# A change to a kernel

A Trainium2 kernel in raw Bass. Each change is traced through the code before it is run; then its result is given, and at the end why.

## The inputs

From the reference program:

~~~python
D_MODEL = 1024
BATCH = 1
SEQ = 512
DEPTH = 1
HEAD_DIM = 64
ATTN_WIDTH = D_MODEL // 2
N_ATTN_HEADS = ATTN_WIDTH // HEAD_DIM
N_KV_HEADS = 2
KV_WIDTH = N_KV_HEADS * HEAD_DIM
WINDOW = 128
BLOCK = 128
ROPE_THETA = 500000.0
ROTARY_DIM = HEAD_DIM // 4
POOL_WINDOWS = (2, 4, 8, 16)
N_POOL_GROUPS = len(POOL_WINDOWS)
POOL_WIDTH = D_MODEL // 2
POOL_GROUP_WIDTH = POOL_WIDTH // N_POOL_GROUPS
MIX_WIDTH = ATTN_WIDTH + POOL_WIDTH
IN_WIDTH = ATTN_WIDTH + 2 * KV_WIDTH + POOL_WIDTH
D_FF = 2816
EPS = 1e-6
DEPTH_2 = 2
CHUNK = 64
ROPE_THETA_2 = 10000.0
A_Q_HEADS = (D_MODEL // 2) // HEAD_DIM
A_KV_HEADS = A_Q_HEADS // 4
A_WINDOW = 128
A_PREV_CHUNKS = A_WINDOW // CHUNK
B_KEY_DIM = 128
B_VAL_DIM = 128
B_HEADS = (D_MODEL // 2) // B_VAL_DIM
B_BLOCK = 32
C_HEADS = D_MODEL // HEAD_DIM
C_PREV_CHUNKS = 8
REL_CLIP = 128
CONV_WIDTH = 3
A_Q_DIM = A_Q_HEADS * HEAD_DIM
A_KV_DIM = A_KV_HEADS * HEAD_DIM
B_QK_DIM = B_HEADS * B_KEY_DIM
B_V_DIM = B_HEADS * B_VAL_DIM
def setup_inputs(seed=0):
    out = dict(first_inputs(seed))
    for name, value in second_inputs(seed + 1).items():
        if name != "x":
            out[name + "_2"] = value
    return out
def setup_inputs(seed=0):
    import zlib
    import numpy as np
    out = dict(_drawn_inputs(seed))
    spreads = {}
    factors = {'sink_logits': 64.0, 'even_sinks_2': 64.0, 'hgrn_norm_w_2': 7.749, 'ffn_conv_b_2': 3.335}
    for name, (base, spread) in spreads.items():
        noise = np.random.default_rng([zlib.crc32(name.encode()), seed]).standard_normal(out[name].shape)
        drawn = base * np.exp(spread * noise) if base else spread * noise
        out[name] = jnp.asarray(drawn.astype(out[name].dtype))
    for name, factor in factors.items():
        out[name] = (out[name] * factor).astype(out[name].dtype)
    return out
~~~

## The kernel

This version passes the check below. Parts that the changes do not touch are left out, as marked.

~~~python
import concourse.bass as bass
import numpy as np
from concourse import mybir
from contextlib import ExitStack
F32 = mybir.dt.float32
F32R = mybir.dt.float32r
U32 = mybir.dt.uint32
U16 = mybir.dt.uint16
ALU = mybir.AluOpType
ACT = mybir.ActivationFunctionType
P = 128
T = 512
# ... lines 13 to 15 left out
KF = F // P
# ... lines 17 to 31 left out
SEVEN = ("up1", "up2", "up3", "up4")
PLAIN = 6
QUAD = KD // 2 * P
XQ = KD // 2 * HALF
# ... lines 36 to 48 left out
    def __init__(self, name, kind, pairs, groups, evac, first=0, lead=0):
        self.name, self.kind, self.pairs, self.groups, self.evac = name, kind, pairs, groups, evac
# ... lines 51 to 69 left out
    _s.q0, _s.g0, _s.p0 = _q, _g, _p
# ... lines 71 to 108 left out
def wait(eng, sem, count):
    if not isinstance(count, int) or count > 0:
        eng.wait_ge(sem, count)
# ... lines 112 to 117 left out
def repeat(eng, n, body, first=0, last=0):
# ... lines 119 to 130 left out
def build(nc, x_t, vecs, weights, mixer_consts, pool_tab, small_consts, pool_w, sinks, rel_bias, out_t, scratch, skew, stop=None):
# ... lines 132 to 134 left out
    with ExitStack() as ctx:
        base = nc.sbuf_base
        place = [(base + 31) // 32 * 32]
        ROOM = T * 4
# ... lines 139 to 155 left out
        gate = new("gate", T)
        gated = new("gated", T)
        up = new("up", T)
        prod = new("prod", T)
        shifted = new("shifted", T + 2)
# ... lines 161 to 163 left out
        rstd = new("rstd", T)
# ... lines 165 to 188 left out
        xq = at("xq", [P, 14 * XQ], F32R, act_at + 32 * ROOM)
        xq32 = at("xq32", [P, 14 * XQ], F32, act_at + 32 * ROOM)
# ... lines 191 to 220 left out
        bank = lambda b, n=1: ps[:, b * T:(b + n) * T]
# ... lines 222 to 244 left out
        pair_done = sem("pair_done")
        evacuated = sem("evacuated")
        gate_ready = sem("gate_ready")
        gated_ready = sem("gated_ready")
        prod_ready = sem("prod_ready")
        prod_hi = sem("prod_hi")
        act_ready = sem("act_ready")
        u_ready = sem("u_ready")
        conv_a = sem("conv_a")
        conv_b = sem("conv_b")
# ... lines 255 to 335 left out
        xq_sum, xq_hi_ready, xq_ready = sem("xq_sum"), sem("xq_hi_ready"), sem("xq_ready")
        seven_done = sem("seven_done")
# ... lines 338 to 407 left out
        def part_col(u, part=0, hh=0, n=1):
# ... lines 409 to 477 left out
        def slot_dve(eng, i, link, between=lambda: None):
# ... lines 479 to 563 left out
        def grouped_col(u, part=0, hh=0, n=1):
# ... lines 565 to 775 left out
        def hgrn_act(eng, g):
# ... lines 777 to 797 left out
            if 0 <= hd < 4 and e == 7:
                eng.wait_ge(hg_tp, 2 * hd + 1)
                eng.activation(chunk(hf, hd), bank(O_BANK), ACT.Copy).then_inc(hg_tb, 1)
            if 0 <= hd < 4 and e == 13:
                eng.wait_ge(hg_tp, 2 * hd + 2)
                eng.activation(chunk(hv, hd), bank(O_BANK), ACT.Copy).then_inc(hg_ta, 1)
# ... lines 804 to 814 left out
            if 0 <= hd < 4 and e == 15:
                eng.wait_ge(hg_gated, hd + 1)
                eng.activation(chunk(mix_hi, 4 + hd), chunk(hg, hd), ACT.Copy).then_inc(mix_hi_ready, 1)
        def hgrn_begin_dve(eng, link):
# ... lines 819 to 822 left out
            eng.tensor_tensor(lb_m[:, 4:8], lb1, lb_s[:, 0:4], ALU.subtract).then_inc(lb_ready, 1)
# ... lines 824 to 827 left out
        def hgrn_dve(eng, g, link):
# ... lines 829 to 849 left out
            if g == 57:
                eng.wait_ge(hg_cum, 1)
                cum = hc[:, :].rearrange("p (b l) -> p b l", l=HGRN_BLOCK)
                eng.tensor_tensor(hf.rearrange("p (b l) -> p b l", l=HGRN_BLOCK),
                                  cum[:, :, HGRN_BLOCK - 1:HGRN_BLOCK].to_broadcast([P, 4 * NHB, HGRN_BLOCK]), cum,
                                  ALU.subtract).then_inc(hg_diff, 1)
# ... lines 856 to 910 left out
        def wait_act(eng, sem, count):
            if not isinstance(count, int):
                count = eng.to_reg(count)
                eng.wait_ge(vec_landed, 16)
            wait(eng, sem, count)
# ... lines 916 to 927 left out
        def tail_product(m, hf):
            return (gate, gated, prod, up)[m % 4] if hf else (gate, gated, prod)[m % 3]
# ... lines 930 to 945 left out
        def last_part(t, q, part):
            n = LAST_TILES[1] * P // 2
            return t[:, q % 2 * PAIR + part * n:q % 2 * PAIR + (part + 1) * n]
# ... lines 949 to 955 left out
        def own_act(f):
            return chunk(act32, (16 + f) % KF)
# ... lines 958 to 961 left out
        def quad(t, n, count=1):
            return t[:, n * QUAD:(n + count) * QUAD]
        def xq_hi_at(n, count=1):
            return slice(n * XQ, (n + count) * XQ)
        def xq_lo_at(n, count=1):
            return slice((7 + n) * XQ, (7 + n + count) * XQ)
        def seven_index(st, f):
            return SEVEN.index(st.name) * (KF - PLAIN) + f - PLAIN
# ... lines 970 to 979 stand in the diff
        def first_piece(t, j):
            w = KD * P // X_LOADS
            return t[:, 0:PAIR].rearrange("p (a k) -> p a k", a=2)[:, :, j * w:(j + 1) * w]
        @block.sync
        def _(sp):
            for st in stages:
                src = weights[st.name]
                def load(i, s, st=st, src=src):
                    per = 2 if st.kind == "in" else 4
                    slot = (st.q0 + s) % 2
                    wait(sp, lo_rounded, st.q0 + s - 1 + per * i)
# ... lines 991 to 1023 left out
                elif st.name in OUT:
# ... lines 1025 to 1058 left out
        def _(pe):
# ... lines 1060 to 1108 left out
            def last_tile_pe(st):
                n, q = DOWNS.index(st.name), st.q0 + 2 * KD - 2
                b = 2 * ((st.g0 + KD - 1) % 2)
                for hf in range(2):
                    for f in range(KF):
# ... lines 1114 to 1125 left out
                        if hf == 1 and f == LAST_TILES[0] - 1:
                            last.then_inc(pair_done, 1)
                        if f == KF - 1:
                            last.then_inc(pair_done if hf else a_done, 1)
# ... lines 1130 to 1144 left out
            def second_pass_pe(st, ready, counted, turn):
                low, base = KD // 2, halves_up_to(st) - KD
                for hf in range(2):
                    for m in range(KD):
# ... lines 1149 to 1167 left out
                        last.then_inc(a_done if hf == 0 else pair_done if j == low - 1 else part_done, 1)
# ... lines 1169 to 1183 left out
            def first_pair_pe(st):
# ... lines 1185 to 1188 left out
                for hf in range(2):
                    for k in range(KD):
# ... lines 1191 to 1200 left out
                        for j in range(2):
# ... lines 1202 to 1209 left out
                            if hf == 1 and k == KD - 1:
                                if j:
                                    last.then_inc(pair_done, 1)
# ... lines 1213 to 1224 left out
            def values_pe(st):
# ... lines 1226 to 1243 left out
                last.then_inc(pair_done, 1)
                for pair in range(1, 4):
# ... lines 1246 to 1248 left out
                    for at_, (kk, n) in enumerate(order):
# ... lines 1250 to 1261 left out
                        if pair % 2 and kk == 3:
                            if n == NB - 1:
                                last.then_inc(pair_done, 1)
# ... lines 1265 to 1270 left out
                    if pair == 2:
                        last.then_inc(pair_done, 1)
# ... lines 1273 to 1282 left out
            def stream_pe(pe, st):
                values_pe(st)
                for g in range(st.lead + 1, IN3_STEPS + 1):
# ... lines 1286 to 1291 left out
                    elif k == 0:
# ... lines 1293 to 1296 left out
                    if k == KD - 1:
                        last.then_inc(pair_done if j % 2 else part_done, 1)
                    if g in SLOTS:
                        slot_pe(pe, SLOTS[g])
            def split_pe(pe, st):
                for g in range(1, KD * KD // 2 + 1):
# ... lines 1303 to 1312 left out
                    if t == 2 * KD - 1:
                        last.then_inc(pair_done, 1)
                    elif end:
# ... lines 1316 to 1319 left out
            def seven_pe(st, f):
# ... lines 1321 to 1326 left out
                    at_ = [slice(c * QUAD + k * P, c * QUAD + (k + 1) * P) for k in range(KD // 2)]
                    return [(w_sum_hi[:, a], w_sum_lo[:, a]) for a in at_]
                def quarter(own, blocks, c, start):
                    for k in range(KD // 2):
                        x_hi = xq[:, c * XQ + k * HALF:c * XQ + (k + 1) * HALF]
                        x_lo = xq[:, (7 + c) * XQ + k * HALF:(7 + c) * XQ + (k + 1) * HALF]
                        last = product(own, *blocks[k], x_hi, x_lo, start and k == 0, k == KD // 2 - 1, more=not start)
# ... lines 1334 to 1343 stand in the diff
                quarter(rb, of_pair(8), 1, True).then_inc(seven_done, 1)
                pe.wait_ge(seven_kept, 3 * n + 2)
                pe.wait_ge(w_sum_lo_ready, 3 * n + 2)
                quarter(ra, of_sum(1), 5, False).then_inc(seven_done, 1)
                pe.wait_ge(seven_kept, 3 * n + 3)
# ... lines 1349 to 1354 stand in the diff
                own = {2: TURN_BANK, 3: TURN_BANK + 1, 4: 3} if a else {}
                mean_at, spread_at = ((6, 10), (MEAN_AT, SPREAD_AT))[a]
                if a:
                    first_pair_pe(st)
                for g in range(2 * KD + 1 if a else 1, end + 1):
                    j, k = divmod(g - 1, KD)
                    q = st.q0 + j // 2
# ... lines 1362 to 1372 left out
                    if k == KD - 1:
                        last.then_inc(pair_done if j % 2 else part_done, 1)
# ... lines 1375 to 1390 left out
            def weave_out_pe(pe, st, a):
                for g in range(1, KD * KD // (2 if a else 1) + 1):
# ... lines 1393 to 1403 left out
                    if t == 2 * KD - 1:
                        last.then_inc(pair_done, 1)
                    elif end:
                        last.then_inc(part_done, 1)
                    grouped_pe(pe, a, slot_at(a, KD * INS[a].groups + g))
                if a:
                    second_pass_pe(st, mix_ready, KD, lambda k: (k + KD // 2) % KD)
            for st in stages:
# ... lines 1412 to 1415 left out
                    stream_pe(pe, st)
                    continue
                if st.name == "out3":
                    split_pe(pe, st)
                elif st.name in OUT:
                    weave_out_pe(pe, st, OUT.index(st.name))
                elif st.kind == "in":
# ... lines 1423 to 1429 stand in the diff
                            slot = (st.q0 + s) % 2
                            opens = isinstance(i, int) and i == 0 and s == 0 and not mixed
                            if opens and halves:
                                first_pair_pe(st)
                                continue
                            follows = halves and isinstance(i, int) and i == 0 and s == 1
                            b = 5 if opens else 2 * ((st.g0 + s) % 2)
                            begins = st.q0 == 0 and s == 0 and isinstance(i, int) and i == 0
                            second = st.q0 == 0 and s == 1 and isinstance(i, int) and i == 0
                            if not begins and not second and not follows:
                                wait(pe, lo_rounded, st.q0 + s + 1 + 2 * i)
                            if not (isinstance(i, int) and i < 2 and s == 0 and not mixed):
                                wait(pe, evacuated, st.g0 + s - 1 + 2 * i)
                            elif i:
                                pe.wait_ge(evacuated, st.g0)
                            for k in range(KD):
# ... lines 1446 to 1461 left out
                                if s == 0:
                                    wait(pe, ready[0], ready[1] + k + 1)
# ... lines 1464 to 1467 left out
                                if s == 1 and isinstance(i, int) and i == 0 and not mixed:
                                    if k == stats_at:
                                        mean_squares(st.stat)
                                    if k == stats_at + 2:
                                        spread_roots(st.stat)
                            last.then_inc(pair_done, 1)
# ... lines 1474 to 1482 left out
                else:
                    a0 = KF * ("down1", "down2", "down3", "down4").index(st.name)
                    def body(i, st=st, a0=a0):
                        for mm in range(2):
# ... lines 1487 to 1490 left out
                            wait(pe, evacuated, st.g0 + mm - 1 + 2 * i)
                            f = 0
                            for half in range(2):
                                s = 2 * mm + half
                                slot = (st.q0 + s) % 2
                                wait(pe, lo_rounded, st.q0 + s + 1 + 4 * i)
# ... lines 1497 to 1502 left out
                                last.then_inc(pair_done, 1)
                    repeat(pe, KD // 2, body, first=1, last=1)
        def round_weights(eng, q, i, per):
            slot = q % 2
            wait(eng, raw_landed[slot], 16 * (q // 2 + 1) + 8 * per * i)
            wait(eng, pair_done, q - 1 + per * i)
            n = PAIR_TILES[q] * P
            w = slice(slot * PAIR, slot * PAIR + n)
            eng.activation(w_hi[:, w], raw[:, w], ACT.Copy).then_inc(hi_rounded, 1)
        def round_piece(eng, piece):
            if piece:
                q, p = piece
                if p == 0:
                    eng.wait_ge(raw_landed[q % 2], 16 * (q // 2 + 1))
                    eng.wait_ge(pair_done, q - 1)
                w = piece_of(q, p)
                eng.activation(w_hi[:, w], raw[:, w], ACT.Copy).then_inc(hi_piece, 1)
# ... lines 1520 to 1527 left out
        def rest_weights(eng, q, i, per):
            slot = q % 2
            wait(eng, hi_rounded, whole_rounds(q) + per * i)
            n = PAIR_TILES[q] * P
            w = slice(slot * PAIR, slot * PAIR + n)
            eng.tensor_tensor(w_lo[:, w], raw[:, w], w_hi[:, w].bitcast(F32), ALU.subtract).then_inc(lo_rounded, 1)
# ... lines 1534 to 1536 left out
        def add_square(eng, r, m, parity):
            wait(eng, sq_ready, KD * r + m + 1)
            wait(eng, ssum_ready, KD * r + m)
# ... lines 1540 to 1549 left out
        def round_x(eng, n, m, col):
            eng.activation(chunk(x_source(n), m), chunk(h, m), ACT.Copy, scale=column(vec, col + m)).then_inc(x_hi_ready, 1)
        def rest_x(eng, n, m, col):
            wait(eng, x_hi_ready, KD * n + m + 1)
            eng.scalar_tensor_tensor(chunk(x_source(n), KD + m), chunk(h, m), column(vec, col + m),
                                     chunk(x_source(n), m).bitcast(F32), ALU.mult, ALU.subtract).then_inc(x_ready, 1)
        @block.scalar
        def _(eng):
            def root(r):
                wait(eng, ms_ready, r + 1)
                eng.activation(std4, bank(STATS_BANK)[:, 0:NB], ACT.Sqrt, bias=lbs[:, 31:32]).then_inc(std_ready, 1)
            def square_half(st, hf, m=KD - 1):
# ... lines 1562 to 1568 left out
                else:
                    eng.wait_ge(evacuated, st.g0 + st.groups - KD + m + 1)
# ... lines 1571 to 1605 left out
            def next_weights_piece(st, q, p):
                if p == 0:
                    eng.wait_ge(raw_landed[(q + 1) % 2], 16 * ((q + 1) // 2 + 1))
                    eng.wait_ge(pair_done, q)
# ... lines 1610 to 1657 left out
            def break_act(st, bar):
                q = st.q0 + st.pairs
                eng.wait_ge(raw_landed[(q - 1) % 2], 16 * ((q - 1) // 2 + 1))
                eng.wait_ge(pair_done, q - 2)
                for part in range(2):
                    eng.activation(last_part(w_hi, q - 1, part), last_part(raw, q - 1, part), ACT.Copy)\
                        .then_inc(hi_rounded if part else last_hi, 1)
# ... lines 1665 to 1667 left out
                if not ends:
                    eng.wait_ge(raw_landed[q % 2], 16 * (q // 2 + 1))
                    eng.activation(tile_half(w_hi, q, 1), tile_half(raw, q, 1), ACT.Copy).then_inc(tile1_hi, 1)
                square_half(st, 0)
                root_half(st, 0)
                if ends:
                    square_half(st, 1)
                    root_half(st, 1)
                    for m in (1, 3, 5, 7):
                        eng.wait_ge(tail_pe, m // 2 + 1)
                        eng.activation(half_chunk(h, m, 1), tail_bank(st, m)[:, cols(1)], ACT.Copy).then_inc(tail_act, 1)
                    return
                eng.wait_ge(pair_done, q - 1)
                eng.activation(tile_half(w_hi, q, 0), tile_half(raw, q, 0), ACT.Copy).then_inc(hi_rounded, 1)
                (value_chunks_act if st.name == "down3" else chunks_act)(st, bar, q)
            def first_tap(st, f):
                layer = SEVEN.index(st.name) - 2
                wait(eng, gated_ready, KF * (layer + 2) + f)
                eng.wait_ge(u_ready, KF * layer + f + 1)
                eng.activation(gate[:, :], shifted[:, 2:], ACT.Identity, bias=column(vec, COL["ffn_conv_b_2"] + layer * KF + f),
                               scale=column(vec, COL["ffn_conv_w_2"] + layer * 3 * KF + 2 * KF + f)).then_inc(conv_a, 1)
            def silu(f, f0):
                eng.wait_ge(gate_ready, f0 + 1 + f)
                wait(eng, prod_ready, f0 + f)
                eng.activation(gated[:, :], gate[:, :], ACT.Silu if f0 < 2 * KF else ACT.Gelu).then_inc(gated_ready, 1)
            def round_pair_summed(st, f):
                n, q = seven_index(st, f), st.q0 + f
                if st.evac == "conv":
                    eng.wait_ge(third_landed, 16 * (n - 2 * (KF - PLAIN) + 1))
                else:
                    eng.wait_ge(w_summed, summed(st, f, 2))
                eng.wait_ge(pair_done, q - 1)
                w = slice(q % 2 * PAIR, (q % 2 + 1) * PAIR)
                eng.activation(w_hi[:, w], raw[:, w], ACT.Copy).then_inc(hi_rounded, 1)
            def round_sum(st, f, c):
                n = seven_index(st, f)
                if st.evac == "conv" and c == 1:
                    eng.wait_ge(fifth_landed, 16 * (n - 2 * (KF - PLAIN) + 1))
                else:
                    eng.wait_ge(w_summed, summed(st, f, (3, 4, 4)[c]))
                if n:
                    eng.wait_ge(seven_done, 6 * (n - 1) + (3, 5, 6)[c])
                eng.activation(quad(w_sum_hi, c), quad(w_sum, c), ACT.Copy).then_inc(w_sum_hi_ready, 1)
            def keep(to, own, done):
                eng.wait_ge(seven_done, done)
                eng.activation(to, own, ACT.Copy).then_inc(seven_kept, 1)
            def round_act(st, f, f0):
                a = SEVEN.index(st.name)
                last = (KF - PLAIN) * (a + 1) - 1
                if f < 4:
                    eng.wait_ge(w_sum_lo_ready, 3 * (last + 1))
                elif f < 10:
                    eng.wait_ge(seven_done, 6 * last + (3, 5, 6)[(f - 4) // 2])
                else:
# ... lines 1722 to 1744 stand in the diff
                more = nxt < KF
                if st.evac == "conv" and f > PLAIN:
# ... lines 1747 to 1760 stand in the diff
                    round_act(st, 2, f0)
                keep(prod[:, HALF:T], rb, 6 * n + 4)
                if st.evac == "conv" and more:
                    round_sum(st, nxt, 1)
                    first_tap(st, f)
                    round_sum(st, nxt, 2)
                    return
                if more:
                    round_sum(st, nxt, 1)
                    round_sum(st, nxt, 2)
                else:
                    for j in range(3, 8 if st.evac == "silu" else 6):
                        round_act(st, j, f0)
                    if st.evac == "conv":
                        first_tap(st, f)
                        for j in range(6, 8):
                            round_act(st, j, f0)
                silu(f, f0)
                if not more:
                    round_weights(eng, st.q0 + KF + 1, 0, 0)
# ... lines 1781 to 1785 left out
            eng.activation(tiny[:, 250:251], vec[:, 0:1], ACT.Copy)
            for j in range(X_LOADS):
                last = j == X_LOADS - 1
                eng.wait_ge(raw_landed[0] if last else first_landed[j], 16)
                eng.activation(first_piece(w_hi, j), first_piece(raw, j), ACT.Copy).then_inc(hi_rounded if last else first_hi, 1)
# ... lines 1791 to 1794 left out
            for p in range(4):
                eng.activation(k_piece(w_hi, 1, p), k_piece(raw, 1, p), ACT.Copy).then_inc(hi_rounded if p == 3 else second_hi, 1)
            for m in range(KD):
                square_apart(eng, 0, m)
            for st in stages:
                if st.name in IN:
                    a = IN.index(st.name)
                    end = KD * st.groups
                    for g in range(1, end + 1):
# ... lines 1804 to 1814 left out
                        if g == end - 12:
                            eng.wait_ge(g_v_ps, a + 1)
                            eng.activation(g_vtok[a][:, :], pair_bank(0), ACT.Copy).then_inc(g_v_done, 1)
# ... lines 1818 to 1836 left out
                if st.name == "in3":
                    for g in range(1, IN3_STEPS + 1):
# ... lines 1839 to 1847 left out
                        if 41 <= g <= 44 or 61 <= g <= 64:
                            fh, n = g // 61, (g - 41) % NB
                            if n == NB - 1:
                                eng.wait_ge(pair_done, st.q0 + 2 * fh + 2)
# ... lines 1852 to 1856 left out
                            eng.activation(chunk(v_tok, NB * fh + n), bank(b), ACT.Copy, scale=inv4[:, n:n + 1]).then_inc(w_v_done, 1)
# ... lines 1858 to 1884 left out
                def pair_step(i, s, per, st=st, f0=f0):
                    f = s + 2 * i
                    if st.evac in ("silu", "conv"):
                        next_weights(i, s, per)
                        wait(eng, gate_ready, f0 + 1 + f)
                        eng.activation(gated[:, :], gate[:, :], ACT.Silu if st.evac == "silu" else ACT.Gelu)\
                            .then_inc(gated_ready, 1)
# ... lines 1892 to 1905 left out
                    if st.evac in ("silu", "conv"):
                        wait_act(eng, prod_ready, f0 + 1 + f)
                        eng.activation(chunk(act, f), prod[:, :], ACT.Copy).then_inc(prod_hi, 1)
# ... lines 1909 to 1930 left out
        def _(eng):
            steps = [0]
            def link(ins):
                steps[0] += 1
                ins.then_inc(dve_step, 1)
                eng.wait_ge(dve_step, steps[0])
            def inverse(r):
                wait(eng, std_ready, r + 1)
                eng.reciprocal(inv4, std4).then_inc(inv_ready, 1)
                wait(eng, spread, r + 1)
            def evacuate_half(st, hf):
                b = 2 * ((st.g0 + KD - 1) % 2) + hf
                if hf:
                    eng.wait_ge(pair_done, st.q0 + st.pairs)
# ... lines 1945 to 2067 left out
            def value_chunks_dve(st, bar, q):
                order = tiles_in_order(st)
                for i in range(len(order) + 2):
# ... lines 2071 to 2076 left out
                    if i == 1:
                        eng.wait_ge(hi_rounded, whole_rounds(q))
                        eng.tensor_tensor(tile_half(w_lo, q, 0), tile_half(raw, q, 0), tile_half(w_hi, q, 0).bitcast(F32),
                                          ALU.subtract).then_inc(lo_rounded, 1)
# ... lines 2081 to 2104 left out
            def break_dve(st, bar):
                q, n = st.q0 + st.pairs, DOWNS.index(st.name)
                eng.wait_ge(last_hi, n + 1)
                eng.tensor_tensor(last_part(w_lo, q - 1, 0), last_part(raw, q - 1, 0), last_part(w_hi, q - 1, 0).bitcast(F32),
                                  ALU.subtract).then_inc(last_lo, 1)
                eng.wait_ge(pair_done, q - 2)
# ... lines 2111 to 2117 left out
                eng.tensor_tensor(last_part(w_lo, q - 1, 1), last_part(raw, q - 1, 1), last_part(w_hi, q - 1, 1).bitcast(F32),
                                  ALU.subtract).then_inc(lo_rounded, 1)
# ... lines 2120 to 2138 left out
                for m in range(KD + 2):
                    if m < KD:
                        scale_half(st, bar, m, 0)
                    if m == 1:
                        eng.wait_ge(hi_rounded, whole_rounds(q))
                        eng.tensor_tensor(tile_half(w_lo, q, 0), tile_half(raw, q, 0), tile_half(w_hi, q, 0).bitcast(F32),
                                          ALU.subtract).then_inc(lo_rounded, 1)
# ... lines 2146 to 2154 left out
            def sum_pair(st, f):
                n, q = seven_index(st, f), st.q0 + f
                own = raw[:, q % 2 * PAIR:(q % 2 + 1) * PAIR]
                g1, _, u1, u2 = (quad(own, k) for k in range(4))
                wait(eng, w_sum_lo_ready, 3 * n)
                if st.evac == "conv":
                    eng.wait_ge(third_landed, 16 * (n - 2 * (KF - PLAIN) + 1))
                else:
                    eng.wait_ge(raw_landed[q % 2], 16 * (q // 2 + 1))
                    eng.tensor_tensor(quad(w_sum, 1), g1, u1, ALU.add).then_inc(w_summed, 1)
                    eng.wait_ge(w_summed, summed(st, f, 1))
                    eng.tensor_tensor(u1, u1, u2, ALU.add).then_inc(w_summed, 1)
                    eng.wait_ge(w_summed, summed(st, f, 2))
                eng.tensor_tensor(quad(w_sum, 0), g1, u1, ALU.add).then_inc(w_summed, 1)
            def fourth_sum(st, f):
                q = st.q0 + f
                eng.wait_ge(w_summed, summed(st, f, 3))
                eng.tensor_tensor(quad(w_sum, 2), quad(w_sum, 0), quad(raw[:, q % 2 * PAIR:(q % 2 + 1) * PAIR], 1), ALU.add).then_inc(w_summed, 1)
            def rest_sum(st, f, c):
                eng.wait_ge(w_sum_hi_ready, 3 * seven_index(st, f) + c + 1)
                eng.tensor_tensor(quad(w_sum_lo, c), quad(w_sum, c), quad(w_sum_hi, c).bitcast(F32), ALU.subtract)\
                    .then_inc(w_sum_lo_ready, 1)
            def rest_act(st, f, f0):
                eng.wait_ge(prod_hi, f0 + f + 1)
                eng.tensor_tensor(chunk(act, act_lo(f)), own_act(f), chunk(act, act_hi(f)).bitcast(F32), ALU.subtract)\
                    .then_inc(act_ready, 1)
            def gated_product(st, f, f0):
# ... lines 2182 to 2188 stand in the diff
                eng.scalar_tensor_tensor(own_act(f)[:, 0:HALF], ra, -1.0, gated[:, 0:HALF], ALU.mult, ALU.mult).then_inc(evacuated, 1)
                eng.wait_ge(fourth_ready, seven_index(st, f) + 1)
                eng.scalar_tensor_tensor(own_act(f)[:, HALF:T], up[:, HALF:T], -1.0, gated[:, HALF:T], ALU.mult, ALU.mult)\
                    .then_inc(prod_ready, 1)
            def scaled_quarters(st):
                for k in range(KD):
                    own = chunk(h, k).rearrange("p (a t) -> p a t", a=2)
                    by = rstd[:, :].rearrange("p (a t) -> p a t", a=2)
                    c, j = 2 * (k // 4), k % 4
                    to = xq32[:, xq_lo_at(c, 2)].rearrange("p (a k t) -> p a k t", a=2, k=KD // 2)[:, :, j, :]
# ... lines 2199 to 2218 stand in the diff
                eng.wait_ge(conv_a, KF * layer + f + 1)
                eng.scalar_tensor_tensor(gate[:, :], shifted[:, 1:T + 1], column(vec, cw + KF), gate[:, :], ALU.mult, ALU.add)\
                    .then_inc(conv_b, 1)
                eng.wait_ge(conv_b, KF * layer + f + 1)
                eng.scalar_tensor_tensor(gate[:, :], shifted[:, 0:T], column(vec, cw), gate[:, :], ALU.mult, ALU.add)\
                    .then_inc(gate_ready, 1)
            def conv_dve(st, f, f0):
# ... lines 2226 to 2233 stand in the diff
                if f > PLAIN:
                    gated_product(st, f - 1, f0)
                if more:
# ... lines 2237 to 2256 stand in the diff
                    rest_sum(st, nxt, 1)
# ... lines 2258 to 2289 stand in the diff
                    return
# ... lines 2291 to 2298 stand in the diff
                eng.wait_ge(seven_kept, 3 * n + 1)
                eng.wait_ge(seven_done, 6 * n + 2)
                eng.tensor_tensor(gate[:, 0:HALF], rc, prod[:, 0:HALF], ALU.add)
                rest_weights(eng, st.q0 + nxt, 0, 0)
                if more:
                    rest_sum(st, nxt, 0)
                else:
                    for j in range(3):
# ... lines 2307 to 2313 stand in the diff
                else:
                    for j in range(3, 6):
                        rest_act(st, j, f0)
                eng.wait_ge(seven_done, 6 * n + 6)
                eng.tensor_tensor(gate[:, HALF:T], rb, up[:, 0:HALF], ALU.add).then_inc(gate_ready, 1)
                if more:
                    rest_sum(st, nxt, 2)
            def seven_last_dve(st, f0):
                gated_product(st, KF - 1, f0)
                for j in range(6, 8):
                    rest_act(st, j, f0)
                rest_weights(eng, st.q0 + KF + 1, 0, 0)
# ... lines 2326 to 2329 left out
            link(eng.memset(shifted[:, 0:2], 0.0))
            for j in range(X_LOADS):
# ... lines 2332 to 2336 left out
                eng.tensor_tensor(first_piece(w_lo, j), first_piece(raw, j), first_piece(w_hi, j).bitcast(F32), ALU.subtract)\
# ... lines 2338 to 2340 left out
            for p in range(4):
# ... lines 2342 to 2345 left out
                eng.tensor_tensor(k_piece(w_lo, 1, p), k_piece(raw, 1, p), k_piece(w_hi, 1, p).bitcast(F32), ALU.subtract)\
                    .then_inc(lo_rounded if p == 3 else second_lo, 1)
            sum_squares(eng, 0, link)
            for st in stages:
                if st.name in IN:
                    a = IN.index(st.name)
                    end = KD * st.groups
                    if a:
                        hgrn_begin_dve(eng, link)
                    for g in range(1, end + 1):
# ... lines 2356 to 2358 left out
                        if g == (8, 31)[a]:
                            if a == 0:
# ... lines 2361 to 2365 left out
                                eng.wait_ge(pair_done, st.q0)
                                link(eng.memset(csum[:, 0:PAD + 1], 0.0))
                            eng.wait_ge(spread, st.stat + 1)
                            eng.tensor_copy(rstd[:, :], bank(STATS_BANK)).then_inc(rstd_ready, 1)
# ... lines 2370 to 2372 left out
                        if g % KD == 0 and (a == 0 or g >= 4 * KD):
                            for j in (0, 1, 2, 3) if a and g == 4 * KD else (g // KD - 1,):
                                wait_tile(eng, st, j)
                                b = {2: TURN_BANK, 3: TURN_BANK + 1, 4: 3}.get(j if a else 0, 2 * ((st.g0 + j) % 2))
                                eng.tensor_tensor(tile_at(a, j), bank(b), rstd[:, :], ALU.mult).then_inc(evacuated, 1)
# ... lines 2378 to 2383 left out
                        if a == 0 and g in (26, 34, 42, 50):
                            p = (g - 26) // KD
                            eng.wait_ge(mix_hi_ready, p + 1)
                            eng.scalar_tensor_tensor(chunk(mix_lo, 4 + p), bank(4 + p), column(vec, COL["pool_scale"] + p),
                                                     chunk(mix_hi, 4 + p).bitcast(F32), ALU.mult, ALU.subtract).then_inc(mix_ready, 1)
# ... lines 2389 to 2429 left out
                if st.name == "in3":
                    def evict_tile(j):
                        wait_tile(eng, st, j)
                        eng.tensor_tensor(chunk(ring, j % 6), bank(2 * ((st.g0 + j) % 2)), rstd[:, :], ALU.mult).then_inc(evacuated, 1)
                    for g in range(1, IN3_STEPS + 1):
# ... lines 2435 to 2444 left out
                        if g == 43:
                            eng.wait_ge(spread, st.stat + 1)
                            eng.tensor_copy(rstd[:, :], bank(STATS_BANK)).then_inc(rstd_ready, 1)
# ... lines 2448 to 2467 left out
                if st.kind == "in" and st.evac in ("silu", "conv", "project"):
                    rest_weights(eng, st.q0 + 2, 0, 0)
                    inverse(st.stat)
                    eng.tensor_copy(rstd[:, :], bank(STATS_BANK)).then_inc(rstd_ready, 1)
                    eng.wait_ge(rstd_ready, ("up1", "in1", "up2", "in2", "up3", "in3", "up4").index(st.name) + 1)
# ... lines 2473 to 2491 left out
                def pair_step(i, s, per, st=st, f0=f0, conv0=conv0, layer=layer):
# ... lines 2493 to 2497 left out
                    if st.evac in ("silu", "conv"):
                        wait(eng, pair_done, done)
                        if st.evac == "silu":
                            eng.tensor_tensor(gate[:, :], bank(b), rstd[:, :], ALU.mult).then_inc(gate_ready, 1)
                            eng.tensor_tensor(up[:, :], bank(b + 1), rstd[:, :], ALU.mult).then_inc(evacuated, 1)
                        else:
                            eng.tensor_tensor(shifted[:, 2:], bank(b), rstd[:, :], ALU.mult).then_inc(u_ready, 1)
                            eng.tensor_tensor(up[:, :], bank(b + 1), rstd[:, :], ALU.mult).then_inc(evacuated, 1)
# ... lines 2506 to 2508 left out
                            wait(eng, u_ready, conv0 + 1 + f)
                            eng.tensor_scalar(prod[:, :], shifted[:, 2:], tap[2], cb, ALU.mult, ALU.add)\
                                .then_inc(conv_a, 1)
                            wait(eng, conv_a, conv0 + 1 + f)
                            eng.scalar_tensor_tensor(gate[:, :], shifted[:, 1:T + 1], tap[1], prod[:, :], ALU.mult, ALU.add)\
                                .then_inc(conv_b, 1)
                            wait(eng, conv_b, conv0 + 1 + f)
                            eng.scalar_tensor_tensor(gate[:, :], shifted[:, 0:T], tap[0], gate[:, :], ALU.mult, ALU.add)\
                                .then_inc(gate_ready, 1)
# ... lines 2518 to 2722 left out
~~~

## The check

Each version is built for the chip and then run in the instruction-level simulator with its race detector on. The run must end, and the outputs must be finite and agree with the reference within bounds. A version can fail by a data race, a semaphore race, a deadlock, NaN or inf, wrong values, a read of memory that it has not written, or a refusal by the build. The simulator fills memory that was never written with NaN and refuses most reads of bytes that still belong to an earlier tile.

## Change 1, to the kernel above

~~~diff
--- before.py
+++ after.py
@@ -970,10 +970,6 @@
         def summed(st, f, count):
             n, whole = seven_index(st, f), 2 * (KF - PLAIN)
             return 4 * n + count if n < whole else 4 * whole + 2 * (n - whole) + count - 2
-        def plain_rounding(st, f):
-            if f >= PLAIN - 2 or (f == 1 if st.evac == "conv" else f == 0):
-                return 0
-            return f + 2 if f else 3
         def seven_banks(st, f):
             b = 2 * ((st.g0 + f) % 2)
             return bank(b)[:, 0:HALF], bank(b + 1)[:, 0:HALF], bank(5 + f % 2)[:, 0:HALF]
@@ -1334,10 +1330,15 @@
                     return last
                 pe.wait_ge(evacuated, st.g0 + f - 1)
                 pe.wait_ge(lo_rounded, q + 1)
+                rests = 4 * SEVEN.index(st.name)
                 if f == PLAIN:
-                    pe.wait_ge(xq_ready, SEVEN.index(st.name) + 1)
+                    pe.wait_ge(xq_ready, rests + 1)
                 quarter(ra, of_pair(0), 0, True).then_inc(seven_done, 1)
+                if f == PLAIN:
+                    pe.wait_ge(xq_ready, rests + 2)
                 quarter(rc, of_pair(4), 2, True).then_inc(seven_done, 1)
+                if f == PLAIN:
+                    pe.wait_ge(xq_ready, rests + 3)
                 pe.wait_ge(seven_kept, 3 * n + 1)
                 pe.wait_ge(w_sum_lo_ready, 3 * n + 1)
                 quarter(ra, of_sum(0), 4, False).then_inc(seven_done, 1)
@@ -1349,6 +1350,8 @@
                 pe.wait_ge(w_sum_lo_ready, 3 * n + 3)
                 quarter(rb, of_sum(2), 3, False).then_inc(seven_done, 1)
                 pe.wait_ge(fourth_ready, n + 1)
+                if f == PLAIN:
+                    pe.wait_ge(xq_ready, rests + 4)
                 quarter(ra, of_pair(12), 6, False).then_inc(pair_done, 1)
             def weave_pe(pe, st, a):
                 end = KD * st.groups
@@ -1423,7 +1426,7 @@
                     mixed = st.evac in ("add", "hold")
                     r_hi, r_lo = (mix_hi, mix_lo) if mixed else (x_source(st.x_index)[:, 0:KD * T], x_source(st.x_index)[:, KD * T:])
                     ready = (mix_ready, KD * ("out1", "out2", "out3").index(st.name)) if mixed else (x_ready, KD * st.x_index)
-                    stats_at = 2 if st.name == "up2" else 5
+                    stats_at = {"up1": 5, "up2": 2, "up3": 3, "up4": 3}[st.name]
                     halves = st.name in ("up3", "up4")
                     def body(i, u=2, st=st, r_hi=r_hi, r_lo=r_lo, ready=ready, mixed=mixed, stats_at=stats_at, halves=halves):
                         for s in range(u):
@@ -1722,23 +1725,35 @@
                     eng.wait_ge(pair_done, st.q0 + KF)
                 eng.wait_ge(prod_ready, f0 + f + 1)
                 eng.activation(chunk(act, act_hi(f)), own_act(f), ACT.Copy).then_inc(prod_hi, 1)
+            def round_quarters(a, *groups):
+                for j in groups:
+                    eng.wait_ge(xq_sum, a + 1)
+                    c, count = 2 * j, min(2, 7 - 2 * j)
+                    eng.activation(xq[:, xq_hi_at(c, count)], xq32[:, xq_lo_at(c, count)], ACT.Copy).then_inc(xq_hi_ready, 1)
+            def plain_act(st, f, f0):
+                a, conv = SEVEN.index(st.name), st.evac == "conv"
+                if 0 < f < PLAIN - 2:
+                    round_weights(eng, st.q0 + f + 2, 0, 0)
+                if f == PLAIN - 2:
+                    round_pair_summed(st, PLAIN)
+                    round_sum(st, PLAIN, 0)
+                if conv and f < PLAIN - 1:
+                    first_tap(st, f)
+                if f == PLAIN - 3:
+                    round_quarters(a, 0)
+                if f == PLAIN - 2:
+                    round_sum(st, PLAIN, 1)
+                    round_sum(st, PLAIN, 2)
+                if f < PLAIN - 1:
+                    silu(f, f0)
+                if f == PLAIN - 3:
+                    round_quarters(a, 1)
+                if f == PLAIN - 2:
+                    round_quarters(a, 2, 3)
             def seven_act(st, f, f0):
                 nxt, a = f + 1, SEVEN.index(st.name)
                 if f < PLAIN:
-                    if plain_rounding(st, f):
-                        round_weights(eng, st.q0 + plain_rounding(st, f), 0, 0)
-                    if st.evac == "conv":
-                        first_tap(st, f)
-                    if f == PLAIN - 2:
-                        round_pair_summed(st, PLAIN)
-                        for c in range(3):
-                            round_sum(st, PLAIN, c)
-                    silu(f, f0)
-                    if f == 2:
-                        eng.wait_ge(xq_sum, a + 1)
-                        for c in (0, 2, 4, 6):
-                            count = min(2, 7 - c)
-                            eng.activation(xq[:, xq_hi_at(c, count)], xq32[:, xq_lo_at(c, count)], ACT.Copy).then_inc(xq_hi_ready, 1)
+                    plain_act(st, f, f0)
                     return
                 n = seven_index(st, f)
                 ra, rb, _ = seven_banks(st, f)
@@ -1747,14 +1762,20 @@
                     silu(f - 1, f0)
                 wait(eng, fourth_ready, n)
                 keep(prod[:, 0:HALF], ra, 6 * n + 1)
+                if f == PLAIN and st.evac == "silu":
+                    silu(f - 1, f0)
+                if f == PLAIN and st.evac == "conv":
+                    first_tap(st, f - 1)
                 if more:
                     round_pair_summed(st, nxt)
                 else:
                     round_weights(eng, st.q0 + KF, 0, 0)
                     for j in range(2):
                         round_act(st, j, f0)
-                eng.wait_ge(prod_ready, f0 + f)
+                wait(eng, prod_ready, f0 + f if f > PLAIN else f0)
                 keep(up[:, 0:HALF], ra, 6 * n + 3)
+                if f == PLAIN and st.evac == "conv":
+                    silu(f - 1, f0)
                 if more:
                     round_sum(st, nxt, 0)
                 else:
@@ -2182,7 +2203,7 @@
                 eng.wait_ge(gated_ready, f0 + f + 1)
                 if f < PLAIN:
                     eng.wait_ge(evacuated, st.g0 + f + 1)
-                    eng.tensor_tensor(own_act(f), gated[:, :], up[:, :], ALU.mult).then_inc(prod_ready, 1)
+                    eng.tensor_tensor(own_act(f), gated[:, :], own_act(f), ALU.mult).then_inc(prod_ready, 1)
                     return
                 ra, _, _ = seven_banks(st, f)
                 eng.wait_ge(pair_done, st.q0 + f + 1)
@@ -2199,20 +2220,19 @@
                     ins = eng.scalar_tensor_tensor(to, own, column(vec, SEVEN_NORM[SEVEN.index(st.name)] + k), by,
                                                    ALU.mult, ALU.mult)
                 link(ins)
-            def sum_quarters(st):
+            def sum_quarters(st, part):
                 x11, x21, x12, x22, s2, s1, s4 = (xq32[:, xq_lo_at(c)] for c in range(7))
-                link(eng.tensor_tensor(s1, x22, x21, ALU.subtract))
-                link(eng.scalar_tensor_tensor(s2, s1, -1.0, x11, ALU.mult, ALU.subtract))
-                eng.tensor_tensor(x21, x11, x21, ALU.subtract)
-                eng.scalar_tensor_tensor(s4, x12, -1.0, s2, ALU.mult, ALU.subtract).then_inc(xq_sum, 1)
-            def rest_quarters(st):
-                a = SEVEN.index(st.name)
-                for j, c in enumerate((0, 2, 4, 6)):
-                    count = min(2, 7 - c)
-                    eng.wait_ge(xq_hi_ready, 4 * a + j + 1)
-                    ins = eng.tensor_tensor(xq[:, xq_lo_at(c, count)], xq32[:, xq_lo_at(c, count)],
-                                            xq[:, xq_hi_at(c, count)].bitcast(F32), ALU.subtract)
-                ins.then_inc(xq_ready, 1)
+                if part == 0:
+                    link(eng.tensor_tensor(s1, x22, x21, ALU.subtract))
+                    link(eng.scalar_tensor_tensor(s2, s1, -1.0, x11, ALU.mult, ALU.subtract))
+                else:
+                    eng.tensor_tensor(x21, x11, x21, ALU.subtract)
+                    eng.scalar_tensor_tensor(s4, x12, -1.0, s2, ALU.mult, ALU.subtract).then_inc(xq_sum, 1)
+            def rest_quarters(st, j):
+                a, c, count = SEVEN.index(st.name), 2 * j, min(2, 7 - 2 * j)
+                eng.wait_ge(xq_hi_ready, 4 * a + j + 1)
+                eng.tensor_tensor(xq[:, xq_lo_at(c, count)], xq32[:, xq_lo_at(c, count)],
+                                  xq[:, xq_hi_at(c, count)].bitcast(F32), ALU.subtract).then_inc(xq_ready, 1)
             def other_taps(st, f):
                 layer = SEVEN.index(st.name) - 2
                 cw = COL["ffn_conv_w_2"] + layer * 3 * KF + f
@@ -2226,8 +2246,8 @@
                 n, nxt = seven_index(st, f), f + 1
                 ra, rb, rc = seven_banks(st, f)
                 more = nxt < KF
+                other_taps(st, f - 1)
                 if f > PLAIN:
-                    other_taps(st, f - 1)
                     rest_sum(st, f, 2)
                 if more:
                     sum_pair(st, nxt)
@@ -2237,20 +2257,25 @@
                     fourth_sum(st, nxt)
                 eng.wait_ge(seven_kept, 3 * n + 1)
                 eng.wait_ge(seven_done, 6 * n + 2)
+                eng.wait_ge(gate_ready, f0 + f)
                 eng.tensor_tensor(shifted[:, 2:2 + HALF], rc, prod[:, 0:HALF], ALU.add)
                 rest_weights(eng, st.q0 + nxt, 0, 0)
-                if more:
+                if f == PLAIN:
+                    gated_product(st, f - 1, f0)
+                elif more:
                     rest_sum(st, nxt, 0)
                 else:
                     for j in range(3):
                         rest_act(st, j, f0)
                 eng.wait_ge(seven_kept, 3 * n + 3)
                 eng.wait_ge(seven_done, 6 * n + 5)
-                wait(eng, prod_ready, f0 + f)
+                wait(eng, prod_ready, f0 + f if f > PLAIN else f0)
                 eng.tensor_tensor(up[:, HALF:T], ra, prod[:, HALF:T], ALU.add).then_inc(fourth_ready, 1)
                 if not more:
                     for j in range(3, 5):
                         rest_act(st, j, f0)
+                if f == PLAIN:
+                    rest_sum(st, nxt, 0)
                 eng.wait_ge(seven_done, 6 * n + 6)
                 eng.tensor_tensor(shifted[:, 2 + HALF:], rb, up[:, 0:HALF], ALU.add).then_inc(u_ready, 1)
                 if more:
@@ -2258,32 +2283,52 @@
                 else:
                     other_taps(st, f)
                     rest_act(st, 5, f0)
+            def plain_dve(st, f, f0):
+                conv = st.evac == "conv"
+                b = 5 if f == 0 else 2 * ((st.g0 + f) % 2)
+                eng.wait_ge(pair_done, st.q0 + f + 1)
+                if conv:
+                    wait(eng, gate_ready, f0 + f)
+                    eng.tensor_tensor(shifted[:, 2:], bank(b), rstd[:, :], ALU.mult).then_inc(u_ready, 1)
+                else:
+                    wait(eng, gated_ready, f0 + f)
+                    eng.tensor_tensor(gate[:, :], bank(b), rstd[:, :], ALU.mult).then_inc(gate_ready, 1)
+                eng.tensor_tensor(own_act(f), bank(b + 1), rstd[:, :], ALU.mult).then_inc(evacuated, 1)
+                if f == 3 and conv:
+                    sum_quarters(st, 1)
+                if 0 < f < PLAIN - 2:
+                    rest_weights(eng, st.q0 + f + 2, 0, 0)
+                if f == PLAIN - 2:
+                    rest_weights(eng, st.q0 + PLAIN, 0, 0)
+                    rest_sum(st, PLAIN, 0)
+                if f == 1:
+                    gated_product(st, 0, f0)
+                if conv and f < PLAIN - 1:
+                    other_taps(st, f)
+                if f == 1:
+                    scaled_quarters(st)
+                    if not conv:
+                        sum_quarters(st, 0)
+                        sum_quarters(st, 1)
+                if f == 2 and conv:
+                    sum_quarters(st, 0)
+                if f == PLAIN - 2:
+                    rest_quarters(st, 1)
+                if 0 < f < PLAIN - 1:
+                    gated_product(st, f, f0)
+                if f == PLAIN - 3:
+                    sum_pair(st, PLAIN)
+                    fourth_sum(st, PLAIN)
+                    rest_quarters(st, 0)
+                if f == PLAIN - 2:
+                    rest_quarters(st, 2)
+                    rest_sum(st, PLAIN, 1)
+                if f == PLAIN - 1:
+                    rest_quarters(st, 3)
+                    rest_sum(st, PLAIN, 2)
             def seven_dve(st, f, f0):
                 if f < PLAIN:
-                    b = 5 if f == 0 else 2 * ((st.g0 + f) % 2)
-                    eng.wait_ge(pair_done, st.q0 + f + 1)
-                    if st.evac == "conv":
-                        eng.tensor_tensor(shifted[:, 2:], bank(b), rstd[:, :], ALU.mult).then_inc(u_ready, 1)
-                    else:
-                        eng.tensor_tensor(gate[:, :], bank(b), rstd[:, :], ALU.mult).then_inc(gate_ready, 1)
-                    wait(eng, prod_ready, f0 + f)
-                    eng.tensor_tensor(up[:, :], bank(b + 1), rstd[:, :], ALU.mult).then_inc(evacuated, 1)
-                    if plain_rounding(st, f):
-                        rest_weights(eng, st.q0 + plain_rounding(st, f), 0, 0)
-                    if st.evac == "conv":
-                        other_taps(st, f)
-                    if f == PLAIN - 2:
-                        sum_pair(st, PLAIN)
-                        fourth_sum(st, PLAIN)
-                        rest_weights(eng, st.q0 + PLAIN, 0, 0)
-                        for c in range(3):
-                            rest_sum(st, PLAIN, c)
-                    gated_product(st, f, f0)
-                    if f == 1:
-                        scaled_quarters(st)
-                        sum_quarters(st)
-                    if f == 3:
-                        rest_quarters(st)
+                    plain_dve(st, f, f0)
                     return
                 if st.evac == "conv":
                     conv_dve(st, f, f0)
@@ -2291,8 +2336,7 @@
                 n, nxt = seven_index(st, f), f + 1
                 ra, rb, rc = seven_banks(st, f)
                 more = nxt < KF
-                if f > PLAIN:
-                    gated_product(st, f - 1, f0)
+                gated_product(st, f - 1, f0)
                 if more:
                     sum_pair(st, nxt)
                     fourth_sum(st, nxt)
@@ -2307,7 +2351,7 @@
                         rest_act(st, j, f0)
                 eng.wait_ge(seven_kept, 3 * n + 3)
                 eng.wait_ge(seven_done, 6 * n + 5)
-                wait(eng, prod_ready, f0 + f)
+                wait(eng, prod_ready, f0 + f if f > PLAIN else f0)
                 eng.tensor_tensor(up[:, HALF:T], ra, prod[:, HALF:T], ALU.add).then_inc(fourth_ready, 1)
                 if more:
                     rest_sum(st, nxt, 1)
~~~

### Trace

1. The diff in order.
- `plain_rounding` is removed.
- PE `seven_pe`: one wait on `xq_ready` becomes four at f == PLAIN, with base `4 * SEVEN.index`.
- `stats_at` becomes 5, 2, 3, 3 by stage.
- ACT gains `round_quarters` and `plain_act`; `seven_act` moves `silu(5)` and `first_tap(5)` into f == 6.
- DVE: the plain product reads `own_act(f)` instead of `up`; `sum_quarters` is split in two; `rest_quarters` goes per group; `conv_dve` and `seven_dve` take over tile 5's product; `plain_dve` is new.
- Buffers: `gate`, `gated`, `up`, `prod`, `shifted`, act32, xq, w_hi, w_lo, w_sum. Semaphores: `xq_*`, `gate_ready`, `gated_ready`, `prod_ready`, `conv_a`.

2. Counts of `xq_ready`. Four `rest_quarters` calls per stage, each `.then_inc(xq_ready, 1)`, give 4a+1..4a+4. DVE order is j=1 (f=4, before the product), j=0, j=2, j=3? The block `if f == PLAIN - 3` is f=3 and runs j=0; f=4 runs j=1 then j=2; f=5 runs j=3. The order is 0,1,2,3. PE waits: quarter 0 needs group 0 (c 0,1), quarter 2 needs group 1 (c 2,3), quarter 1 needs group 0, `of_sum(0)` with c=4 and `of_sum(1)` with c=5 need group 2 (+3), c=3 needs group 1, and c=6 needs group 3 (+4). Each wait precedes its use.

3. ACT order of `xq_hi_ready`: group 0 at f=3 before `silu(3)`, group 1 after `silu(3)`, groups 2 and 3 after `silu(4)`. DVE waits 4a+j+1, the same order. `xq_sum` is one increment per stage, a+1. In conv it comes from `sum_quarters(st, 1)` at DVE f=3, just after evacuation; in silu at f=1.

4. Does conv group 0 on ACT at f=3 block a DVE dependency? ACT f=3: `round_weights(q0+5)`, `first_tap(3)` (waits `u_ready` of 3 and `gated_ready` KF·(layer+2)+3), then `round_quarters(0)`, `silu(3)`. DVE f=3: u(3), evacuate, `sum_quarters(1)`, `rest_weights(q0+5)` on hi rounding, `other_taps(3)` on `conv_a`, `gated_product(3)` on `silu(3)`, `sum_pair`, `fourth_sum`, `rest_quarters(0)`. No cycle.

5. Is `sum_quarters(st,0)` ordered with part 1 and `scaled_quarters`? Its operations are linked; `scaled_quarters` links its last instruction, and the DVE is a strict FIFO. In part 1, `x21` is overwritten after s1 read it in the linked part 0. `s4` reads s2, linked. `x21` is read later by ACT after `xq_sum`, which sits on the following DVE instruction, as the removed text also had it.

6. f=4. ACT: `round_pair_summed(6)` waits `w_summed` 2 in silu (sum_pair at DVE f=3), `third_landed` in conv, and `pair_done` q0+5. That is `eng.wait_ge(pair_done, q - 1)` with q = q0+6, the pair of f=4. Then `round_sum(6,0)` waits `w_summed` 3; `first_tap(4)`; sums 1, 2; `silu(4)`; quarters 2, 3. DVE f=4: waits `pair_done` q0+5; u(4); evacuate; `rest_weights(q0+6)`; `rest_sum(6,0)`; `other_taps(4)`; `rest_quarters(1)` (ACT issued it in f=3); product(4); `rest_quarters(2)`; `rest_sum(1)`. Ordered.
Does w_lo for q0+6 get overwritten while PE reads q0+4? `hi_rounded` came after `pair_done` q0+5, so it is free.

7. Weight rounding for pairs q0+3..q0+5: f=1,2,3 round q0+3, q0+4, q0+5. The removed function gave `f + 2 if f else 3`, so silu f=0 gave 3 and f=1 gave 3; with `f == 0` returning 0 for silu, f=1,2,3 gave 3,4,5. For conv, f=0 gave 3, f=1 gave 0, then 4 and 5. In conv the round of q0+3 now happens at f=1. Rounding q0+3 waits `pair_done` q0+2 (f=1 done). PE f=2 uses q0+2, rounded before. No cycle. `rest_weights` uses `whole_rounds(q)` as before.

8. f=5. ACT in `plain_act(5)`: all conditions are false, so nothing. DVE f=5: waits `pair_done` q0+6; conv waits `gate_ready` f0+5; writes `shifted`, `own_act(5)`; `rest_quarters(3)`; `rest_sum(2)`. In silu it writes `gate` after `gated_ready` f0+5. Then DVE f=6, silu: `gated_product(5)` waits `gated_ready` f0+6. ACT f=6 silu: the elided line before `if ... f > PLAIN` ends with `silu(f - 1, f0)` only for conv above 6; then `wait(fourth_ready, n)`, `keep(prod[:, 0:HALF], ra, 6n+1)`, then `silu(5)`. PE's quarter 0 waits `evacuated` g0+5 and `xq_ready` +1, both given by DVE by then. PE waits `lo_rounded` q+1, from rest at f=4. So `seven_done` 6n+1 arrives, `silu(5)` runs, and the product follows. No cycle.

9. Can `keep` to `prod[:, 0:HALF]` overwrite something live? In plain tiles `prod` is not read or written. Does `keep(up[:, 0:HALF])` conflict? `up` is no longer used by plain tiles, which is why the wait at f=6 falls back to `f0`: `wait(eng, prod_ready, f0 + f if f > PLAIN else f0)`.

10. `silu` waits: `gate_ready` f0+1+f and `prod_ready` f0+f. At f=1, `prod_ready` f0+1 comes from `gated_product(0)`, now at DVE f=1 after evacuation. DVE f=1 silu: waits `gated_ready` f0+1, writes gate(1), evacuates, `rest_weights(q0+3)`, product(0). ACT f=1: `round_weights(q0+3)` then `silu(1)`. Fine. Conv f=0: `first_tap(0)` on ACT, `other_taps(0)` on DVE, `silu(0)` on ACT. At conv f=1, DVE waits `gate_ready` f0+1 on its own taps before overwriting `shifted`; `first_tap(0)` ended by `conv_a`. `first_tap(1)` writes `gate` after `gated_ready` +1. `gated_product(0)` precedes `other_taps(1)`. ordered.

11. Is `own_act(f)` = `chunk(act32, (16+f) % KF)` free when tile f evacuates? f=0 is written earlier than before: the old product write followed `gated_ready`. KF = 2816/128 = 22, so f=0..5 maps to chunks 16..21, and f=6 to chunk 0. xq lies at `act_at + 32 * ROOM`, of size 14·XQ·4 bytes = 14·4·256·4 = 57344 = 28 ROOM, so ROOMs 32..59. Act layout lies in elided lines, but act32 chunks 16..21 were written at f=0..5 in the passing code too.

12. Does x of the normed input (`x_source`) overlap act chunks 16..21? The old write at f=0 followed `pair_done` q0+1 through `gate_ready` and `gated_ready`; the new write follows `pair_done` q0+1 as well. PE at f=2 was unconstrained by either, so an overlap with x would already race. The down reads of the previous layer ended before this stage's matmuls.

13. The product reads and writes `own_act(f)` in place, same access pattern, waits `evacuated` g0+f+1, which covers the evacuation's write. For f=5 in f=6, `evacuated` g0+6 holds. In-place elementwise with identical patterns has no shifted overlap.
Does `evacuated` at f > 5 still match? `gated_product` for f≥6 increments it, one each; unchanged. PE f=6 waits g0+5: met by tile 4. Its banks ra, rb have parity of f=4, and rc is `bank(5 + f % 2)` = bank 5, read by tile 0's evacuation long before.

14. Bank 6 or 5 against STATS: `stats_at` for up3/up4 moves 5→3, up1 5. `mean_squares` at k==3 and `spread_roots` at k==5 of s=1 on PE. Where does PE wait? `mean_squares` waits on squares, `spread_roots` on `inverse(st.stat)`; DVE does `rest_weights(q0+2)`, `inverse`, before tile 0. ACT `root` lies in elided lines and must precede its wait on PE. Earlier placement only stalls PE: DVE's `x_ready` writes precede. A cycle would need `x_ready` k=3..7 to follow `rstd`; `first_pair_pe` already consumed all k for up3/up4. So no cycle. up1: key "up1" keeps 5. But the key lookup `{"up1"...}[st.name]` is evaluated for every stage reaching that branch.

15. Which stages reach it? The branch is `elif st.kind == "in"`, after `stream_pe` (in3), `split_pe` for out3 and `elif st.name in OUT`. `mixed` caters for "add"/"hold" stages with names out1, out2, out3. `if st.name == "out3"` handles out3, and `OUT.index` has `weave_out_pe(pe, st, a)` with a in 0,1 for out1 and out2. in1, in2 go to `weave_pe` in the elided lines 1412 to 1415, as the rounding loops of `IN` show. The rstd list names exactly up1, in1, up2, in2, up3, in3, up4. Only up1..up4 remain, so no KeyError follows.

16. conv f=6 on DVE: `other_taps(5)` waits `conv_a` of 5; ACT `first_tap(5)` comes after `keep(…, 6n+1)`, which waits `fourth_ready` n and `seven_done` 6n+1. `first_tap(5)` waits `gated_ready` ...+5 = tile 4's silu, and writes `gate`, read last by `silu(4)`. DVE then `sum_pair(7)`, `fourth_sum`, waits `seven_kept` 3n+1 (`keep`), `seven_done` 6n+2, and `gate_ready` f0+6 from its own taps. Then `shifted[:, 2:2+HALF]`, `rest_weights(q0+7)` on ACT's `round_pair_summed(7)`: waits `pair_done` q0+6, `third_landed`. Then `gated_product(5)` waits `gated_ready` f0+6: ACT `silu(5)` follows `keep(up, 6n+3)`. `seven_done` 6n+3 needs PE's `of_sum(0)`, with `w_sum_lo_ready` 3n+1 (DVE f=4), `seven_kept` 3n+1, `xq_ready` +3 (f=4). No circle.

17. conv f=6 continued: ACT after `silu(5)`: `round_sum(7,0)` waits `w_summed`, `seven_done` 6n+3; `keep` at 6n+4. DVE: waits `seven_kept` 3n+3, writes up second half and `fourth_ready`, then `rest_sum(7,0)`. `seven_kept` 3n+3 needs `seven_done` 6n+4, given by PE's quarter 1 after of_sum(0). `seven_done` 6n+5 needs `w_sum_lo_ready` 3n+2, given at f=4. `rest_sum(7,0)` later than before is not awaited by PE until f=7. `sum_pair(7)` waits `w_sum_lo_ready` 3·(n+1), n of f=6, i.e. all three rests of 6, which `rest_sum(6,2)` at f=5 completes; ACT's third hi rounding was at f=4. But `quad(w_sum, 0)` and `quad(w_sum, 2)` are overwritten only after.

18. Does `sum_pair(6)` at DVE f=3 start too early? It waits `w_sum_lo_ready` 3n and `raw_landed` of slot q0+6 (conv `third_landed`). The sync loads of q0+6 wait `lo_rounded` q0+5, given by `rest_weights(q0+4)` at f=2, before. Not blocked. It writes raw u1 in place in slot q0+6; `rest_weights(q0+5)` uses the other slot. The w_sum buffers are new at this point; the first n of later stages has 3n satisfied at the previous stage's end, and the last hi reads finished. w_sum_hi overwrite in `round_sum` waits `seven_done` 6(n-1)+...; and `w_sum_lo` overwrites at f=4 follow that `hi`.

19. Hi/lo xq overwritten: ACT `round_quarters` writes xq hi at f=3. In the next stage, act chunks aliasing this region were read by down matmuls, finished before this stage. `scaled_quarters` stays at f=1.

20. Tile 6 in silu: `seven_dve` writes `gate[:, 0:HALF]` after `gated_product(5)`, which implied `silu(5)` had read `gate`. `up[:, HALF:T]` is written after waiting `prod_ready` f0 only, beside the `seven_kept` and `seven_done` waits; any previous reader, in an earlier stage, is covered by the `link` wait in `scaled_quarters`. ACT's `up[:, 0:HALF]` keep waits `seven_done`, long after.

21. Weighing. The riskiest access is the early in-place use of `own_act(f)`, closed by `eng.wait_ge(evacuated, st.g0 + f + 1)` and the f=0 `pair_done` wait; the moved `silu(5)` is closed by `gated_ready` f0+6. The remaining doubt is the elided placement of the statistics and of the act layout. The forecast is that it passes.

Verdict before the run: it passes the check (chance of passing: 76 in 100).

### Result

The version passed the check. It also gave the right result on a Trainium2 chip.

## Why change 1 passed

A near version failed with a data race:

~~~text
RaceCondition: Single-core race (core 0)
WRITE(shifted_59) without proper synchronization with prior op READ(shifted_59) which is DVE instruction #1416, but this WRITE is only synchronized with DVE instructions through #1415.
[cut]
~~~

From that version to this one:

~~~diff
--- before.py
+++ after.py
@@ -2254,13 +2254,13 @@
                 if f > PLAIN:
                     gated_product(st, f - 1, f0)
-                    if more:
-                        fourth_sum(st, nxt)
+                if more:
+                    fourth_sum(st, nxt)
                 eng.wait_ge(seven_kept, 3 * n + 1)
                 eng.wait_ge(seven_done, 6 * n + 2)
+                eng.wait_ge(gate_ready, f0 + f)
                 eng.tensor_tensor(shifted[:, 2:2 + HALF], rc, prod[:, 0:HALF], ALU.add)
                 rest_weights(eng, st.q0 + nxt, 0, 0)
                 if f == PLAIN:
                     gated_product(st, f - 1, f0)
-                    fourth_sum(st, nxt)
                 elif more:
                     rest_sum(st, nxt, 0)
~~~

The easiest break is in `conv_dve` at f == `PLAIN`. It issues `other_taps(st, f - 1)`, whose last instruction reads `shifted[:, 0:T]` and increments `gate_ready`. It then writes `shifted[:, 2:2 + HALF]` for tile 6.

For f above `PLAIN`, `gated_product(st, f - 1, f0)` stands before that write. Its `gated_ready` wait goes through ACT's `silu` and so implies the taps ended. At f == 6 the product was moved behind the write. The new `eng.wait_ge(gate_ready, f0 + f)` asks for f0+6, which tile 5's last tap supplies. The kernel before the change did tile 5's product in its plain step, before `conv_dve`.

The near version lacked this wait. Its message reports WRITE(`shifted_59`) against READ #1416, synchronized only through #1415. Likely the read is the last tap, and #1415 the middle tap covered by `conv_b`; the message does not name the pair. The same hunk moves `fourth_sum` ahead of the write. It touches no `shifted`, but it waits on `w_summed`, which `sum_pair` increments on this queue after the last tap, so that wait may cover the read too. The pair of versions does not separate the two changes.

The deciding rule comes from the message: the checker wants a wait that proves the read finished, or an explicit drain, between a DVE read and a later DVE overwrite. The Trainium skill's Vector engine page calls the automatic DRAIN after every DVE op a start-to-start gap, not a visibility fence, but measures no such overwrite after a read. Whether the near version would fail on a chip was not run.

The trace in hindsight. The forecast was right. Step 16 came closest: it lists the `gate_ready` f0+6 wait "from its own taps" just before the write to `shifted`, but treats it as a link in a deadlock check and never asks what it protects. Step 21 names `own_act(f)` as the riskiest access instead. Step 7 first says that the removed function gave 3 for silu at f=0, which is false: it returned 0 there, as the same step then says. Steps 11, 12, 14, 15 and 19 rest partly on left-out lines: the act layout, the statistics code and the stage dispatch. The passing result settles those doubts for this version.

To carry over. When work is deferred past a buffer's next write on the same DVE queue, check whether its semaphore wait also proved the buffer's last read finished; if so, a wait that proves the read finished, most plainly one on the read's own increment, or an explicit drain must stand before the write.
